# A change to a kernel

A Trainium2 kernel in Tile. Each change is traced through the code before it is run; then its result is given, and at the end why.

## The inputs

From the reference program:

~~~python
D_MODEL = 1024
BATCH = 1
SEQ = 256
DEPTH = 1
MLA_HEADS = 8
MLA_NOPE = 64
MLA_ROPE = 32
MLA_QK = MLA_NOPE + MLA_ROPE
MLA_V = 64
MLA_W = MLA_HEADS * MLA_V
MLA_Q_RANK = 256
MLA_KV_RANK = 128
ROPE_THETA = 10000.0
Q_BLOCK = 128
RWKV_HEADS = 8
RWKV_N = 64
RWKV_W = RWKV_HEADS * RWKV_N
DECAY_LORA = 64
AAA_LORA = 64
GATE_LORA = 128
MIX_W = MLA_W + RWKV_W
MLA_IN = MLA_Q_RANK + MLA_KV_RANK + MLA_ROPE
RWKV_IN = 3 * RWKV_W + DECAY_LORA + AAA_LORA + GATE_LORA
IN_W = MLA_IN + RWKV_IN
N_GROUPS = 4
EXPERTS_PER_GROUP = 8
N_EXPERTS = N_GROUPS * EXPERTS_PER_GROUP
TOP_K = 2
D_EXPERT = 256
NORM_EPS = 1e-6
LNX_EPS = 64e-5
DEPTH_2 = 2
D_PLE = 256
D_POOL = 512
D_CONV = D_MODEL - D_POOL
POOL_WINDOWS = (2, 4, 8, 16)
N_POOL_GROUPS = len(POOL_WINDOWS)
POOL_GROUP_DIM = D_POOL // N_POOL_GROUPS
CONV_WIDTH = 31
D_IN_PROJ = D_POOL + 2 * D_CONV
D_FF_DENSE = 2816
N_EXPERTS_2 = 8
D_FF_EXPERT = 3584
N_DENSE = (DEPTH_2 + 1) // 2
N_MOE = DEPTH_2 // 2
LN_EPS = 1e-5
def setup_inputs(seed=0):
    out = dict(first_inputs(seed))
    for name, value in second_inputs(seed + 1).items():
        if name != "x":
            out[name + "_2"] = value
    return out
def setup_inputs(seed=0):
    import zlib
    import numpy as np
    out = dict(_drawn_inputs(seed))
    spreads = {}
    factors = {'g_cq': 39.512,
     'rw_k_k': 44.671,
     'rw_k_a': 3.895,
     'rw_lnx_g': 7.944,
     'rw_lnx_b': 34.814,
     'b_group': 39.959,
     'b_expert': 22.173,
     'pool_scale_2': 5.848,
     'conv_b_2': 6.229,
     'conv_ln_g_2': 21.887,
     'conv_ln_b_2': 24.998,
     'g_kn': 16.512,
     'g_ckv': 3.293,
     'g_qn': 3.153,
     'g_mla_out': 6.902,
     'g_ffn': 4.526}
    for name, (base, spread) in spreads.items():
        noise = np.random.default_rng([zlib.crc32(name.encode()), seed]).standard_normal(out[name].shape)
        drawn = base * np.exp(spread * noise) if base else spread * noise
        out[name] = __import__('jax').numpy.asarray(drawn.astype(out[name].dtype))
    for name, factor in factors.items():
        out[name] = (out[name] * factor).astype(out[name].dtype)
    return out
~~~

## The kernel

This version passes the check below. Parts that the changes do not touch are left out, as marked.

~~~python
import math
from contextlib import ExitStack
import concourse.bass as bass
import concourse.tile as tile
from concourse import mybir
from concourse.masks import make_identity
F32 = mybir.dt.float32
F32R = mybir.dt.float32r
I32 = mybir.dt.int32
U32 = mybir.dt.uint32
AF = mybir.ActivationFunctionType
ALU = mybir.AluOpType
AX = mybir.AxisListType
PSUM = bass.MemoryType.PSUM
ADD, SUB, MUL = ALU.add, ALU.subtract, ALU.mult
MAX, MIN, EQ = ALU.max, ALU.min, ALU.is_equal
P = 128
D = 1024
KC = D // P
NT = 2
TOK = 256
NEG = -1.0e30
INV_FREQ = [10000.0 ** (-i / 16.0) for i in range(16)]
# ... lines 24 to 26 left out
TWO_PI_INV = 1.0 / (2.0 * math.pi)
class Kern:
    def __init__(self, nc, tc, ctx):
        self.nc, self.tc, self.ctx = nc, tc, ctx
        self.n = 0
        self.const = ctx.enter_context(tc.tile_pool(name="const", bufs=1))
    def nm(self, s):
        self.n += 1
        return f"{s}_{self.n}"
    def psum(self, ctx, bufs=8, name="ps"):
        return ctx.enter_context(self.tc.tile_pool(name=name, bufs=bufs, space=PSUM))
    def ps(self, pool=None):
        return (pool or self.ps_pool).tile([P, 512], F32, tag="ps", name=self.nm("ps"))
    def t(self, pool, shape, dt=F32, tag=None, bufs=None):
        n = self.nm(tag or "t")
        if tag is None:
            tag = n
        kw = {} if bufs is None else {"bufs": bufs}
        return pool.tile(list(shape), dt, tag=tag, name=n, **kw)
    def c(self, shape, dt=F32):
        return self.t(self.const, shape, dt)
    def base_consts(self):
        nc = self.nc
        self.one = self.c([P, 1])
        nc.vector.memset(self.one, 1.0)
        self.ident = self.c([P, P])
        make_identity(nc, self.ident)
        self.ones = self.c([P, P])
        nc.gpsimd.memset(self.ones, 1.0)
        self.upper = self.c([P, P])
        nc.gpsimd.memset(self.upper, 1.0)
        nc.gpsimd.affine_select(out=self.upper, in_=self.upper, pattern=[[1, P]], compare_op=ALU.is_gt,
                                fill=0.0, base=0, channel_multiplier=-1)
    def stream_pools(self, ctx, raw=6, split=3, side="left"):
        tc = self.tc
        self.raw = ctx.enter_context(tc.tile_pool(name="raw", bufs=raw, reuse_waits="tile", side=side))
        self.spl = ctx.enter_context(tc.tile_pool(name="spl", bufs=split, reuse_waits="tile", side=side))
    def load(self, src, kc, n, room=None, queue=None):
        r = self.t(self.raw, [P, kc, n], F32, tag="raw") if room is None else room.rearrange("p (k n) -> p k n", k=kc)
        (queue or self.nc.sync).dma_start(r, src.rearrange("(k p) n -> p k n", p=P))
        return r
    def split(self, src, shape=None, hi=None, lo=None, parts=1):
        nc = self.nc
        if hi is None:
            shape = shape or list(src.shape)
            hi = self.t(self.spl, shape, F32R, tag="whi")
            lo = self.t(self.spl, shape, F32R, tag="wlo")
        parts = min(parts, src.shape[1]) if len(src.shape) > 2 else 1
        n = src.shape[1] // parts
        for i in range(parts):
            o = (slice(None), slice(i * n, (i + 1) * n))
            self.last = [nc.scalar.activation(hi[o], src[o], AF.Copy).ins, nc.vector.tensor_sub(lo[o], src[o], hi[o]).ins]
        return hi, lo
    def behind(self, after):
        ctx = ExitStack()
        for i in after or ():
            ctx.enter_context(self.tc.issue_after(i))
        return ctx
    def mm3(self, out, a, b, first, last):
        mm = self.nc.tensor.matmul
        mm(out, a[0], b[0], start=first, stop=False)
        mm(out, a[0], b[1], start=False, stop=False)
        mm(out, a[1], b[0], start=False, stop=last)
    def warm(self, func, after=None):
        src = self.one if after is None else after
        o = self.c([P, 1])
        self.nc.scalar.activation(o, src, func, scale=0.0, bias=self.one)
    def columns(self, pool, items, tmp):
        nc = self.nc
        out, group, rows = {}, [], 0
        groups = []
        for name, ap in items:
            n = ap.shape[0]
            if rows + n > P:
                groups.append((group, rows))
                group, rows = [], 0
            group.append((name, ap, rows, n))
            rows += n
        groups.append((group, rows))
        for group, rows in groups:
            st = self.t(tmp, [P, P], F32, tag="colst", bufs=3)
            for name, ap, r0, n in group:
                nc.sync.dma_start(st[r0:r0 + n, :], ap)
            ps = self.ps()
            nc.tensor.transpose(ps[:, :rows], st[:rows, :], self.ident[:rows, :rows])
            tab = self.t(pool, [P, P])
            nc.vector.tensor_copy(tab[:, :rows], ps[:, :rows])
            for name, ap, r0, n in group:
                out[name] = tab[:, r0:r0 + n]
        return out
    def rstd(self, pool, ss, n, eps, shape=None):
        nc = self.nc
        v = self.t(pool, list(ss.shape), F32, **(dict(tag="rstd", bufs=4) if ss.shape[1] < P else dict(tag="rstdw", bufs=1)))
        nc.vector.tensor_scalar(v, ss, 1.0 / n, eps, op0=MUL, op1=ADD)
        nc.vector.reciprocal(v, v)
        nc.scalar.activation(v, v, AF.Sqrt)
        return v
    def transpose_rows(self, rows, hi, lo, col=None, bias=None, full=None):
        nc = self.nc
        for c in range(KC):
# ... lines 127 to 137 left out
def mixer1(K, a, x, late, beside):
    nc, tc = K.nc, K.tc
    with ExitStack() as ctx:
        def open_pool(name, bufs=1, side="left"):
            cx = ctx.enter_context(ExitStack())
            p_ = cx.enter_context(tc.tile_pool(name=name, bufs=bufs, reuse_waits="tile", side=side))
            return cx, p_
        pool = open_pool("m1")[1]
        tmp = open_pool("m1t", 2)[1]
        ctxL, poolL = open_pool("m1L")
        ctxA, poolA = open_pool("m1A")
        tmpA = ctxA.enter_context(tc.tile_pool(name="m1At", bufs=2, reuse_waits="tile"))
        K.stream_pools(ctxA, 4, 3)
        K.ps_pool = K.psum(ctxA)
        T = lambda shape, dt=F32: K.t(pool, shape, dt)
        L = lambda shape, dt=F32: K.t(poolL, shape, dt)
        A = lambda shape, dt=F32: K.t(poolA, shape, dt)
        W = lambda shape, tag, dt=F32, bufs=None: K.t(tmp, shape, dt, tag=tag, bufs=bufs)
        WB = lambda shape, tag, dt=F32, bufs=None: K.t(tmpB, shape, dt, tag=tag, bufs=bufs)
        WC = lambda shape, tag, dt=F32, bufs=None: K.t(tmpC, shape, dt, tag=tag, bufs=bufs)
        WA = lambda shape, tag, dt=F32, bufs=None: K.t(tmpA, shape, dt, tag=tag, bufs=bufs)
        row = lambda ap: ap.rearrange("l (n p) -> (l n) p", p=P)
        cols = K.columns(pool, [("g_mix", row(a["g_mix"]))], tmp)
# ... lines 161 to 174 left out
        K.transpose_rows(xr, hT[0], hT[1], col=cols["g_mix"])
# ... lines 176 to 240 left out
        def feats(col0, width, each):
            for m in range(width // P):
                if m % 2 == 0:
                    w = K.split(early[0] if col0 == 1952 else w_in(col0 + m * P))
                ps = K.ps()
                for c in range(KC):
                    K.mm3(ps[:, :TOK], tuple(z[:, c, (m % 2) * P:(m % 2 + 1) * P] for z in w),
                          tuple(z[:, c, :] for z in hT), c == 0, c == KC - 1)
                each(m, ps[:, :TOK])
        def shifted(dst, ps, f):
            nc.scalar.activation(dst, ps, AF.Copy, scale=omu[:, f:f + 1])
            nc.vector.scalar_tensor_tensor(dst[:, 1:], ps[:, :TOK - 1], cols["mu"][:, f:f + 1], dst[:, 1:],
                                           op0=MUL, op1=ADD)
# ... lines 254 to 266 left out
        sg = A([P, NT, 512])
# ... lines 268 to 284 left out
        SC = -math.exp(-0.5)
# ... lines 286 to 303 left out
        nc.scalar.activation(gam, gam, AF.Exp, scale=SC)
        X = L([P, 4, NT, 6, 64])
        BK = L([P, 4, NT, 4, 64])
# ... lines 307 to 309 left out
        def r_each(m, ps):
            shifted(rr[:, m, :], ps, m)
            nc.vector.tensor_tensor(sl(X, m, 0, 1), nat(rr[:, m, :]), nat(ei[:, m, :]), op=MUL)
# ... lines 313 to 315 left out
        def k_each(m, ps):
            shifted(kr[:, m, :], ps, 4 + m)
            nc.scalar.activation(kk[:, m, :], kr[:, m, :], AF.Copy, scale=cols["k_k"][:, m:m + 1])
            sq = WA([P, TOK], "sq")
            nc.scalar.activation(sq, kk[:, m, :], AF.Square)
            nc.tensor.matmul(kn[32 * m:32 * m + 32, :TOK], bo[:, 48:80], sq, start=True, stop=True)
            ka = WA([P, TOK], "ka")
            nc.vector.tensor_scalar(ka, ag[:, m, :], cols["k_a"][:, m:m + 1], oka[:, m:m + 1], op0=MUL, op1=ADD)
            nc.vector.tensor_tensor(kr[:, m, :], kr[:, m, :], ka, op=MUL)
            nc.vector.tensor_tensor(sl(BK, m, 1, 2), nat(kr[:, m, :]), nat(ev[:, m, :]), op=MUL)
        feats(928, 512, k_each)
        def v_each(m, ps):
            f = 8 + m
            for t in range(NT):
                dst = X[:, m, t, 4:6, :].rearrange("p j s -> p (j s)")
                nc.scalar.activation(dst, ps[:, t * P:(t + 1) * P], AF.Copy, scale=omu[:, f:f + 1])
                lo_ = 1 - t
                nc.vector.scalar_tensor_tensor(dst[:, lo_:], ps[:, t * P + lo_ - 1:t * P + P - 1],
                                               cols["mu"][:, f:f + 1], dst[:, lo_:], op0=MUL, op1=ADD)
# ... lines 335 to 358 left out
        K.ps_pool = K.psum(ctx, 4, "ps1")
        ps_mla = K.psum(ctx, 4, "ps2")
        ctxC, poolC = open_pool("m1C")
        tmpC = ctxC.enter_context(tc.tile_pool(name="m1Ct", bufs=2, reuse_waits="tile"))
# ... lines 363 to 386 left out
        nc.scalar.activation(cos, ang, AF.Sin, scale=0.5)
# ... lines 388 to 410 left out
        SCALE = 96 ** -0.5
# ... lines 412 to 502 left out
        tmpB = ctxB.enter_context(tc.tile_pool(name="m1Bt", bufs=2, reuse_waits="tile", side="right"))
        hf = lambda j: slice(64 * j, 64 * j + 64)
        HG, GR = [], []
# ... lines 506 to 523 left out
        v4 = lambda z: z.rearrange("p (h s) -> p h s", h=4)
        def level(u, lev):
            o = WB([P, 4, P], "Hl", bufs=6)
            nc.gpsimd.tensor_tensor(o, HG[u[0]][:, 4 * u[1]:4 * u[1] + 4, :],
                                    lmask[:, lev, :].unsqueeze(1).to_broadcast([P, 4, P]), op=MUL)
            return o
        def each4(lhs, rhs, n=P):
            ps = K.ps()
            for h in range(4):
                nc.tensor.matmul(ps[:, h * n:(h + 1) * n], lhs[:, h, :], rhs(h), start=True, stop=True)
            return ps[:, :4 * n].rearrange("p (h s) -> p h s", h=4)
# ... lines 535 to 556 left out
        UV = [K.t(poolB, [P, 512]) for _ in range(4)]
        BKr = []
        TPT = K.t(poolB, [P, 4, 4, 64])
        Uv = [K.t(poolB, [P, 8, 64]) for _ in range(NT)]
        for t in range(NT):
# ... lines 562 to 573 left out
            VV = WB([P, 512], "Hl", bufs=6)
# ... lines 575 to 593 left out
        S = None
        for c in range(4):
# ... lines 596 to 634 left out
            if c < 3:
                S = S2
# ... lines 637 to 641 left out
        late_pool = lambda name, bufs: late.enter_context(tc.tile_pool(name=name, bufs=bufs, reuse_waits="tile", side="right"))
        poolD, tmpD = late_pool("m1D", 1), late_pool("m1Dt", 2)
        K.stream_pools(late, 2, 2, "right")
        WD = lambda shape, tag, dt=F32, bufs=None: K.t(tmpD, shape, dt, tag=tag, bufs=bufs)
# ... lines 646 to 697 left out
def iota_row(K, pool, n, base=0, dt=F32):
    nc = K.nc
    it = K.t(pool, [P, n], I32, tag=f"ioti{n}", bufs=1)
    nc.gpsimd.iota(it, pattern=[[1, n]], base=base, channel_multiplier=0)
    o = K.t(pool, [P, n], F32, tag=f"iotf{n}", bufs=1)
    nc.gpsimd.tensor_copy(o, it)
    return o
def top2(K, pool, vals, iota, n, scale=None):
    nc = K.nc
    W = lambda shape, tag, dt=F32: K.t(pool, shape, dt, tag=tag, bufs=2)
# ... lines 708 to 717 left out
        nc.vector.tensor_tensor(w1, w1, scale, op=MUL)
    nc.vector.tensor_tensor(w2, w1, d, op=MUL)
    return f8, w1, w2
def moe1_small(K, a, pool):
    nc = K.nc
    T = lambda shape: K.t(pool, shape)
    E = 32
# ... lines 725 to 733 left out
def moe1(K, a, x, wpool, small, cap=32):
    nc, tc = K.nc, K.tc
    E, F = 32, 256
    with ExitStack() as ctx:
        def open_pool(name, bufs=1):
            return ctx.enter_context(tc.tile_pool(name=name, bufs=bufs, reuse_waits="tile", side="right"))
        pool, tmp, more = open_pool("e1"), open_pool("e1t", 2), open_pool("e1w")
        T = lambda shape, dt=F32: K.t(pool, shape, dt)
        W = lambda shape, tag, dt=F32, bufs=None: K.t(tmp, shape, dt, tag=tag, bufs=bufs)
# ... lines 743 to 770 left out
        ps = K.ps()
# ... lines 772 to 816 left out
        ps = K.ps()
# ... lines 818 to 832 left out
        acc = [K.ps() for _ in range(4)]
# ... lines 834 to 908 left out
        ps = K.ps()
# ... lines 910 to 915 left out
        with tc.If(n > cap):
            tT = W([P, KC, TOK], "xg")
            for k in range(KC):
                ps = K.ps()
                for t in range(NT):
                    for i in range(2):
                        nc.tensor.matmul(ps[:, t * P:(t + 1) * P], xn[i].bitcast(F32)[:, t, k * P:(k + 1) * P], K.ident,
                                         start=(i == 0), stop=(i == 1))
                nc.vector.tensor_scalar(tT[:, k, :], ps[:, :TOK], gp[:, k:k + 1], None, op0=MUL)
            with tc.For_i(0, E, 1) as e:
# ... lines 926 to 930 left out
                for t in range(NT):
                    ps = K.ps()
                    for k in range(KC):
                        nc.tensor.matmul(ps, tT[:, k, t * P:(t + 1) * P], w[:, :, k, :], start=(k == 0), stop=(k == KC - 1))
                    sg, hid = W([P, F], "sg", bufs=1), W([P, F], "hid")
                    nc.scalar.activation(sg, ps[:, :F], AF.Silu)
                    nc.vector.tensor_tensor(hid.rearrange("q (k p) -> q p k", k=2), sg.rearrange("q (p k) -> q p k", k=2),
                                            ps[:, F:].rearrange("q (p k) -> q p k", k=2), op=MUL)
                    pt = K.ps()
                    for k in range(2):
                        nc.tensor.transpose(pt[:, k * P:(k + 1) * P], hid[:, k * P:(k + 1) * P], K.ident)
                    hT = W([P, 2, P], "hT")
                    nc.scalar.activation(hT, pt[:, :256].rearrange("p (k s) -> p k s", k=2), AF.Copy)
# ... lines 944 to 948 left out
                        nc.vector.scalar_tensor_tensor(o, ps, over[:, t, 0:1], o, op0=MUL, op1=ADD)
                sh = W([P, NT, E], "sh")
                nc.vector.tensor_copy(sh, over)
                nc.vector.tensor_copy(over[:, :, 0:E - 1], sh[:, :, 1:E])
ALPHA = 4.0 ** 0.25
PARTS = 4
EX = 60
class Block2:
    def __init__(self, K, a, x):
        self.K, self.a, self.x = K, a, x
    def room(self, pool, xg_bufs):
        self.pool, self.xg_bufs = pool, xg_bufs
        self.pw = self.T([P, NT, D])
    def phase(self, name, f, *args):
        with self.K.tc.tile_pool(name=name, bufs=2, reuse_waits="tile") as self.tmp:
            f(*args)
    def T(self, shape, dt=F32):
        return self.K.t(self.pool, shape, dt)
    def W(self, shape, tag, dt=F32, bufs=None):
        return self.K.t(self.tmp, shape, dt, tag=tag, bufs=bufs)
    def pair(self, shape=(P, KC, TOK)):
        return tuple(self.K.t(self.pool, list(shape), F32R, tag=tag) for tag in ("xTh", "xTl"))
    def params(self, pool):
        with self.K.tc.tile_pool(name="pst", bufs=2, side="right") as tmp:
            self.params_(pool, tmp)
    def params_(self, pool, tmp):
        K, a = self.K, self.a
        row = lambda ap: ap.rearrange("l (n p) -> (l n) p", p=P)
        self.cols = K.columns(pool, [
            ("scale", row(a["pool_scale_2"])), ("cb", row(a["conv_b_2"])), ("lg", row(a["conv_ln_g_2"])),
            ("lb", row(a["conv_ln_b_2"]))] + [
            (f"w{l}", a["conv_w_2"][l].rearrange("j (c p) -> (j c) p", p=P)) for l in range(2)], tmp)
    def pads(self):
        K, nc = self.K, self.K.nc
        self.rc = self.W([P, 4, TOK], "rc", bufs=1)
        cnt = iota_row(K, self.tmp, 16, base=1)
        for g in range(4):
            nc.gpsimd.memset(self.rc[:, g, 16:], 1.0 / (2 << g))
            nc.gpsimd.tensor_scalar(self.rc[:, g, :16], cnt, float(2 << g), None, op0=MIN)
        nc.vector.reciprocal(self.rc[:, :, :16], self.rc[:, :, :16])
        self.vpad = self.W([P, 4 * (TOK + 30)], "vpad", bufs=1).rearrange("p (m t) -> p m t", m=4)
        nc.gpsimd.memset(self.vpad[:, :, 0:30], 0.0)
        self.upad = self.W([P, 4 * (TOK + 30)], "upad", bufs=1)[:, :4 * (TOK + 16)].rearrange("p (m t) -> p m t", m=4)
        nc.gpsimd.memset(self.upad[:, :, 0:16], 0.0)
    def rows_T(self, hl, tiles=range(NT)):
        K, nc = self.K, self.K.nc
        for t in tiles:
            for q in range(2):
                ps = K.ps()
                for c in range(4):
                    cc = 4 * q + c
                    nc.tensor.transpose(ps[:, c * P:(c + 1) * P], self.x[:, t, cc * P:(cc + 1) * P], K.ident)
                o = lambda z: z[:, 4 * q:4 * q + 4, t * P:(t + 1) * P]
                K.split(ps.rearrange("p (c t) -> p c t", c=4), hi=o(hl[0]), lo=o(hl[1]))
    def feat(self, hl, wh, m, ps):
        K = self.K
        k0 = 0
        total = sum(w[0].shape[1] for w in wh)
        for w in wh:
            for c in range(w[0].shape[1]):
                K.mm3(ps, tuple(z[:, c, m * P:(m + 1) * P] for z in w), tuple(z[:, k0 + c, :] for z in hl),
                      k0 + c == 0, k0 + c == total - 1)
            k0 += w[0].shape[1]
    def quarter(self, src, q, h):
        return self.K.split(self.K.load(src[q * 512:(q + 1) * 512, h * 512:(h + 1) * 512], 4, 512), parts=PARTS)
    def rows_out(self, hl, src, acc, halves=(0, 1), ahead={}, hook=None):
        K = self.K
        after, ws = None, {}
        for q in halves:
            for t, h in ((0, 0), (0, 1), (1, 0), (1, 1)) if q else ((0, 0), (1, 0), (0, 1), (1, 1)):
                if (q, h) not in ws:
                    with K.behind(after):
                        ws[q, h] = ahead[q, h] if (q, h) in ahead else self.quarter(src, q, h)
                for c in range(4):
                    cc = 4 * q + c
                    K.mm3(acc[t][h], tuple(z[:, cc % z.shape[1], t * P:(t + 1) * P] for z in hl),
                          tuple(z[:, c, :] for z in ws[q, h]), cc == 0, cc == KC - 1)
                if hook:
                    hook()
                    hook, after = None, K.last
    def norm(self, acc, gname, bname, l, tags=("lng", "lnb"), size=D, bufs=1):
        K, nc, a, x = self.K, self.K.nc, self.a, self.x
        gb = [self.W([P, size], tag, bufs=bufs)[:, :D] for tag in tags]
        nc.scalar.dma_start(gb[0], a[gname][l:l + 1, :].to_broadcast([P, D]))
        nc.scalar.dma_start(gb[1], a[bname][l:l + 1, :].to_broadcast([P, D]))
        for t in range(NT):
            st = self.W([P, 2, 6], "bst")
            for h in range(2):
                o = x[:, t, h * 512:(h + 1) * 512]
                if acc is not None:
                    nc.vector.scalar_tensor_tensor(o, o, ALPHA, acc[t][h], op0=MUL, op1=ADD)
                nc.vector.bn_stats(st[:, h, :], o)
            mv = self.W([P, 2], "mv")
            nc.vector.bn_aggr(mv, st.rearrange("p a b -> p (a b)"))
            rs = K.rstd(self.tmp, mv[:, 1:2], 1, 1e-5)
            o = x[:, t, :]
            nc.vector.scalar_tensor_tensor(o, o, mv[:, 0:1], gb[0], op0=SUB, op1=MUL)
            nc.vector.scalar_tensor_tensor(o, o, rs, gb[1], op0=MUL, op1=ADD)
    def mixer(self, l):
        K, nc, a, x = self.K, self.K.nc, self.a, self.x
        col = lambda n, m: self.cols[n][:, 4 * l + m:4 * l + m + 1]
        self.pads()
        xT = self.pair()
        self.rows_T(xT)
        win = a["w_in_2"][l]
        blk = lambda c0: [K.split(K.load(win[q * 512:(q + 1) * 512, c0:c0 + 512], 4, 512), parts=PARTS) for q in range(2)]
        taps = lambda m, j: self.cols[f"w{l}"][:, 4 * j + m:4 * j + m + 1]
        w = blk(0)
        cat = [self.W([P, 4, TOK], tag, F32R, 1) for tag in ("cath", "catl")]
        pw = self.W([P, 4 * TOK], "cbtl", bufs=1)[:, :2 * TOK].rearrange("p (a d) -> p a d", a=4)
        nc.scalar.dma_start(pw, a["pool_w_2"][l].rearrange("g c d -> c g d"))
        ds = []
        for m in range(4):
            ps = K.ps()
            self.feat(xT, w, m, ps[:, :TOK])
            u = self.upad[:, m, :]
            nc.scalar.activation(u[:, 16:], ps[:, :TOK], AF.Copy)
            s0 = u
            for q in range(m + 1):
                s1 = self.W([P, TOK + 16], "win", bufs=2)
                nc.gpsimd.tensor_copy(s1[:, 0:1 << q], s0[:, 0:1 << q])
                nc.gpsimd.tensor_tensor(s1[:, 1 << q:], s0[:, 1 << q:], s0[:, :TOK + 16 - (1 << q)], op=ADD)
                s0 = s1
            d = self.W([P, TOK], "pd", bufs=4)
            nc.gpsimd.tensor_tensor(d, s0[:, 16:], self.rc[:, m, :], op=MUL)
            nc.gpsimd.tensor_tensor(d, d, u[:, 16:], op=SUB)
            ds.append(d)
        wg, wv = blk(1024), blk(512)
        y = self.W([P, 4, TOK], "cy", bufs=1)
        for m in range(4):
            pg, pv = K.ps(), K.ps()
            self.feat(xT, wg, m, pg[:, :TOK])
            self.feat(xT, wv, m, pv[:, :TOK])
            sg = self.W([P, TOK], "sgate", bufs=1)
            nc.scalar.activation(sg, pg[:, :TOK], AF.Sigmoid)
            v = self.vpad[:, m, :]
            nc.vector.tensor_tensor(v[:, 30:], sg, pv[:, :TOK], op=MUL)
        on_v = (31, 31, 21, 0)
        for j in range(31):
            for m in range(4):
                if j < on_v[m]:
                    v = self.vpad[:, m, j:j + TOK]
                    if j == 0:
                        nc.vector.tensor_scalar(y[:, m, :], v, taps(m, 0), col("cb", m), op0=MUL, op1=ADD)
                    else:
                        nc.vector.scalar_tensor_tensor(y[:, m, :], v, taps(m, j), y[:, m, :], op0=MUL, op1=ADD)
        for m in range(2, 4):
            ps = K.ps()
            n = on_v[m]
            for j in range(n, 31):
                if (j - n) % 16 == 0:
                    diag = self.W([P, 16, P], "diag", bufs=2)
                i = (j - n) % 16
                nc.scalar.activation(diag[:, i, :], K.ident, AF.Copy, scale=taps(m, j))
                nc.tensor.matmul(ps[:, :TOK], diag[:, i, :], self.vpad[:, m, j:j + TOK], start=(j == n), stop=(j == 30))
            if n:
                nc.vector.tensor_tensor(y[:, m, :], ps[:, :TOK], y[:, m, :], op=ADD)
            else:
                nc.scalar.activation(y[:, m, :], ps[:, :TOK], AF.Identity, bias=col("cb", m))
        ps = K.ps()
        for m in range(4):
            nc.tensor.matmul(ps[:, :TOK], K.ones, y[:, m, :], start=(m == 0), stop=(m == 3))
        sq = self.W([P, 4, TOK], "rc", bufs=1)
        for m in range(4):
            nc.vector.scalar_tensor_tensor(y[:, m, :], ps[:, :TOK], -1.0 / 512, y[:, m, :], op0=MUL, op1=ADD)
            nc.scalar.activation(sq[:, m, :], y[:, m, :], AF.Square)
        ps = K.ps()
        for m in range(4):
            nc.tensor.matmul(ps[:, :TOK], K.ones, sq[:, m, :], start=(m == 0), stop=(m == 3))
        rs = K.rstd(self.tmp, ps[:, :TOK], 512, 1e-5)
        for m in range(4):
            ps = K.ps()
            nc.tensor.matmul(ps[:, :TOK], pw[:, m, :], ds[m], start=True, stop=True)
            nc.scalar.activation(cat[0][:, m, :], ps[:, :TOK], AF.Copy, scale=col("scale", m))
            nc.vector.scalar_tensor_tensor(cat[1][:, m, :], ps[:, :TOK], col("scale", m), cat[0][:, m, :], op0=MUL, op1=SUB)
        acc = [[K.ps() for _ in range(2)] for _ in range(NT)]
        wo = {(0, h): self.quarter(a["w_out_2"][l], 0, h) for h in range(2)}
        self.rows_out(cat, a["w_out_2"][l], acc, (0,), wo)
        sp = K.t(self.pool, [P, KC, TOK], F32R, tag="xTl")
        sp = (sp[:, 0:4, :], sp[:, 4:8, :])
        for m in range(4):
            nc.vector.tensor_tensor(y[:, m, :], y[:, m, :], rs, op=MUL)
            nc.scalar.activation(y[:, m, :], y[:, m, :], AF.Silu, scale=col("lg", m), bias=col("lb", m))
            K.split(y[:, m, :], hi=sp[0][:, m, :], lo=sp[1][:, m, :])
        products = self.ple_part(l)
        w = [K.split(K.load(a["conv_pw_2"][l], 4, 512), parts=PARTS)]
        cat = [self.W([P, 4 * TOK], tag, F32R, 1).rearrange("p (c t) -> p c t", c=4) for tag in ("cbth", "cbtl")]
        for m in range(4):
            ps = K.ps()
            self.feat(sp, w, m, ps[:, :TOK])
            K.split(ps[:, :TOK], hi=cat[0][:, m, :], lo=cat[1][:, m, :])
        self.rows_out(cat, a["w_out_2"][l], acc, (1,))
        products(0)
        products(1)
        self.norm(acc, "ln1_g_2", "ln1_b_2", l, ("upad", "vpad"), 4 * (TOK + 30))
        self.xT = self.pair()
        for t in range(NT):
            self.rows_T(self.xT, (t,))
            self.after = K.last
    def ple_part(self, l):
        K, nc, a = self.K, self.K.nc, self.a
# ... lines 1150 to 1153 left out
        pT = (pT[:, 0:2, :], pT[:, 2:4, :])
        for c in range(2):
            ps = K.ps()
            for t in range(NT):
                nc.tensor.transpose(ps[:, t * P:(t + 1) * P], pr[t][:, c * P:(c + 1) * P], K.ident)
            K.split(ps[:, :TOK], hi=pT[0][:, c, :], lo=pT[1][:, c, :])
        hl = [self.W([P, 2, D], "diag", F32R, 2) for _ in range(2)]
        w = K.split(K.load(a["ple_w_2"][l], 2, D), hi=hl[0], lo=hl[1], parts=2)
        def products(t):
            for h in range(2):
                ps = K.ps()
                for c in range(2):
                    K.mm3(ps, tuple(z[:, c, t * P:(t + 1) * P] for z in pT),
                          tuple(z[:, c, h * 512:(h + 1) * 512] for z in w), c == 0, c == 1)
                nc.scalar.activation(self.pw[:, t, h * 512:(h + 1) * 512], ps, AF.Copy)
        return products
    def ple(self, l, out=None):
        K, nc, a, x = self.K, self.K.nc, self.a, self.x
        xT = self.pair()
        acc = [[K.ps() for _ in range(2)] for _ in range(NT)]
        self.rows_T(xT, (0,))
        self.rows_out(xT, a["ple_gate_w_2"][l], acc, hook=lambda: self.rows_T(xT, (1,)))
        for t in range(NT):
            for h in range(2):
                g = self.W([P, 512], "pg")
                nc.scalar.activation(g, acc[t][h], AF.Sigmoid)
                nc.vector.tensor_tensor(g, g, self.pw[:, t, h * 512:(h + 1) * 512], op=MUL)
                o = x[:, t, h * 512:(h + 1) * 512]
                nc.vector.tensor_tensor(o, o, g, op=ADD)
                if out is not None:
                    nc.sync.dma_start(out[0, t * P:(t + 1) * P, h * 512:(h + 1) * 512], o)
    def dense(self):
        K, nc, a = self.K, self.K.nc, self.a
        xT, after = self.xT, self.after
        acc = [[K.ps() for _ in range(2)] for _ in range(NT)]
        nf = 2816 // P
        todo = None
        for f in range(nf + 1):
            u, m = divmod(f, 2)
            if f < nf:
                if m == 0:
                    c0 = u * 256
                    w1 = [K.split(K.load(a["dense_w1_2"][0, :, c0:c0 + 256], KC, 256))]
                    w3 = [K.split(K.load(a["dense_w3_2"][0, :, c0:c0 + 256], KC, 256))]
                ps = K.ps()
                self.feat(xT, w1, m, ps[:, :TOK])
# ... lines 1200 to 1217 left out
    def moe(self, cap=P):
        K, nc, tc, a, x = self.K, self.K.nc, self.K.tc, self.a, self.x
        E, NS = 8, 7
# ... lines 1221 to 1228 left out
        ps = K.ps()
# ... lines 1230 to 1252 left out
        ps = K.ps()
# ... lines 1254 to 1269 left out
        ps = K.ps()
# ... lines 1271 to 1280 left out
        def gather(hots, n, g):
            for k in range(KC):
                ps = K.ps()
                for i in range(2):
                    for t in range(NT):
                        nc.tensor.matmul(ps[:, i * n:(i + 1) * n], xs[i][:, t, k * P:(k + 1) * P], hots(t),
                                         start=(t == 0), stop=(t == NT - 1))
                nc.scalar.activation(g[0][:, k, :n], ps[:, :n], AF.Copy)
                nc.vector.tensor_copy(g[1][:, k, :n], ps[:, n:2 * n])
        count = [0]
        def load(src, kc, n):
            i = count[0]
            count[0] += 1
            if i in early:
                return early[i]
            return K.load(src, kc, n, spare(i) if i % 7 > 4 and i < EX else None)
        def half(src, g, off, s):
            c0 = s * 512
            ps = K.ps()
            for q in range(2):
                w = K.split(load(src[q * 512:(q + 1) * 512, c0:c0 + 512], 4, 512))
                for c in range(4):
                    cc = 4 * q + c
                    K.mm3(ps, tuple(z[:, cc, off:off + P] for z in g), tuple(z[:, c, :] for z in w),
                          cc == 0, cc == KC - 1)
            return ps
        def hidden(pg, pu):
            sg, hd = self.W([P, 512], "sg", bufs=1), self.W([P, 512], "hd")
            nc.scalar.activation(sg, pg, AF.Silu)
            nc.vector.tensor_tensor(hd, sg, pu, op=MUL)
            return hd
        def turned(hd):
            pt = K.ps()
            for c in range(4):
                nc.tensor.transpose(pt[:, c * P:(c + 1) * P], hd[:, c * P:(c + 1) * P], K.ident)
            hT = (self.W([P, 512], "hTh", F32R), self.W([P, 512], "hTl", F32R))
            return K.split(pt, hi=hT[0], lo=hT[1])
        def down(w2, hT, acc, s):
            c0 = s * 512
            for q in range(2):
                w = K.split(load(w2[c0 + q * 256:c0 + (q + 1) * 256, :], 2, D))
                for h in range(2):
                    for c in range(2):
                        cc = 2 * q + c
                        K.mm3(acc[h], tuple(z[:, cc * P:(cc + 1) * P] for z in hT),
                              tuple(z[:, c, h * 512:(h + 1) * 512] for z in w),
                              s == 0 and cc == 0, s == NS - 1 and cc == 3)
        def finish(acc, hotT, weight, last=False):
            for h in range(2):
                d = K.split(acc[h]) if last else K.split(acc[h], hi=self.W([P, 512], "dh", F32R, 1), lo=self.W([P, 512], "dl", F32R, 1))
                for t in range(NT):
                    ps = K.ps()
                    for i in range(2):
                        nc.tensor.matmul(ps, hotT[:, t, :], d[i], start=(i == 0), stop=(i == 1))
                    o = x[:, t, h * 512:(h + 1) * 512]
                    nc.vector.scalar_tensor_tensor(o, ps, weight(t), o, op0=MUL, op1=ADD)
        def transposed(hots):
            ps = K.ps()
            for t in range(NT):
                nc.tensor.transpose(ps[:, t * P:(t + 1) * P], hots(t).bitcast(F32), K.ident)
            hotT = self.W([P, NT, P], "hotT", F32R)
            nc.vector.tensor_copy(hotT, ps[:, :TOK].rearrange("p (t q) -> p t q", t=2))
            return hotT
        def pair_of(e):
            h = self.W([P, NT, 2, P], "hot", F32R)
            for t in range(NT):
                for i in range(2):
                    nc.vector.tensor_scalar(h[:, t, i, :], slots, slot[:, t, e + i:e + i + 1], None, op0=EQ)
            g = tuple(self.W([P, KC * TOK], tag, F32R, self.xg_bufs).rearrange("p (k t) -> p k t", k=KC) for tag in ("xgh", "xgl"))
            gather(lambda t: h[:, t].rearrange("p e s -> p (e s)"), 2 * P, g)
            return g, h
# ... lines 1352 to 1375 left out
        with tc.If(n > cap):
            for r0 in range(cap, TOK, P):
                sl, cb, ci = self.W([P, NT, E], "fsl", bufs=1), self.W([P, NT, E], "fcb", bufs=1), self.W([P, E], "fci", F32, 1)
                nc.vector.tensor_scalar(sl, slot, -float(r0), None, op0=ADD)
                nc.vector.tensor_copy(cb, comb)
                nc.vector.tensor_copy(ci, cnt)
                with tc.For_i(0, E, 1) as e:
# ... lines 1383 to 1385 left out
                    with tc.If(ne_ > r0):
                        h2 = self.W([P, NT, 2, P], "hot", F32R)[:, :, 0, :]
                        for t in range(NT):
                            nc.vector.tensor_scalar(h2[:, t, :], iota, sl[:, t, 0:1], None, op0=EQ)
                        g = tuple(self.W([P, KC * TOK], tag, F32R, self.xg_bufs).rearrange("p (k t) -> p k t", k=KC) for tag in ("xgh", "xgl"))
                        gather(lambda t: h2[:, t, :], P, g)
                        hotT = transposed(lambda t: h2[:, t, :])
                        pick = lambda n_: a[n_][0, bass.ds(e, 1)].rearrange("e k f -> (e k) f")
                        acc = [K.ps() for _ in range(2)]
                        for s in range(NS):
                            hd = hidden(half(pick("exp_w1_2"), g, 0, s), half(pick("exp_w3_2"), g, 0, s))
                            down(pick("exp_w2_2"), turned(hd), acc, s)
                        finish(acc, hotT, lambda t: cb[:, t, 0:1])
                    for z, shp in ((sl, [P, NT, E]), (cb, [P, NT, E])):
                        s2 = self.W(shp, "fsh", bufs=2)
                        nc.vector.tensor_copy(s2, z)
                        nc.vector.tensor_copy(z[:, :, 0:E - 1], s2[:, :, 1:E])
                    s3 = self.W([P, E], "fs3", bufs=1)
                    nc.vector.tensor_copy(s3, ci)
                    nc.vector.tensor_copy(ci[:, 0:E - 1], s3[:, 1:E])
        self.norm(None, "ln2_g_2", "ln2_b_2", 1, ("xgh", "xgl"), KC * TOK, self.xg_bufs)
def whole(tc, a, out):
    nc = tc.nc
    with ExitStack() as ctx:
        K = Kern(nc, tc, ctx)
        x = K.c([P, NT, D])
        for t in range(NT):
            nc.sync.dma_start(x[:, t, :], a["x"][0, t * P:(t + 1) * P, :])
        K.base_consts()
        B = Block2(K, a, x)
        b2c = ctx.enter_context(tc.tile_pool(name="b2c", bufs=1))
        with ExitStack() as late:
            small = []
            def beside():
                B.params(b2c)
                small.extend(moe1_small(K, a, b2c))
            w_out = mixer1(K, a, x, late, beside)
            K.ps_pool = K.psum(ctx)
            c1 = ctx.enter_context(ExitStack())
            wpool = c1.enter_context(tc.tile_pool(name="wp", bufs=5, reuse_waits="tile"))
            w_out()
        moe1(K, a, x, wpool, small)
        c1.close()
        with ExitStack() as c2:
            pool = c2.enter_context(tc.tile_pool(name="b2", bufs=1, reuse_waits="tile"))
            K.stream_pools(c2, 6, 4)
            B.room(pool, 2)
            for l in range(2):
                B.phase(f"mix{l}", B.mixer, l)
                if l == 0:
                    B.phase("ffn", B.dense)
                else:
                    B.phase("moe", B.moe)
                B.phase(f"ple{l}", B.ple, l, out if l else None)
_INS = ['x', 'positions', 'g_mix', 'w_in', 'g_cq', 'w_uq', 'g_ckv', 'w_uk', 'w_uv', 'g_qn', 'g_kn', 'g_mla_out',
# ... lines 1441 to 1445 left out
_OUT = ((1, 256, 1024), 'float32')
def kernel(**inputs):
# ... lines 1448 to 1452 left out
    for name in _INS:
        a = _np.ascontiguousarray(inputs[name])
        arrays[f"in_{name}_dram"] = a
        args[name] = nc.dram_tensor(f"in_{name}_dram", a.shape, mybir.dt.from_np(a.dtype), kind="ExternalInput").ap()
    dt = mybir.dt.from_np(_np.dtype(_OUT[1]))
    out = nc.dram_tensor("out_0_dram", _OUT[0], dt, kind="ExternalOutput").ap()
# ... lines 1459 to 1463 left out
~~~

## The check

Each version is built for the chip and then run in the instruction-level simulator with its race detector on. The run must end, and the outputs must be finite and agree with the reference within bounds. A version can fail by a data race, a semaphore race, a deadlock, NaN or inf, wrong values, a read of memory that it has not written, or a refusal by the build. The simulator fills memory that was never written with NaN and refuses most reads of bytes that still belong to an earlier tile. Tile gives a tile its slot at its first write; tiles of one tag take their slots in the order in which the code first writes them, while other ready work may be reordered; a deadlock over slots is found when the kernel is built. The race detector takes semaphore waits and drains, with what follows from them, as order. Queue order serves between TensorE's matmuls and transposes, except in the row-tile case below; on another engine it does not order a compute instruction's write after an earlier compute instruction's read, whatever the distance. It also counts as data races, when nothing orders them, two engines on one PSUM bank and 32-partition quadrant, reads included; two matmuls from different row tiles of one tiling mode into one bank and quadrant; and two Pool instructions in which different Q7 cores both read or both write the same 16 partitions, the cores being counted from each operand's start partition. A wait on an engine's compute instruction covers its earlier compute instructions. Most reads of SBUF or PSUM bytes last written under another tensor's name are refused, padding included.

## Change 1, to the kernel above

~~~diff
--- before.py
+++ after.py
@@ -952,6 +952,11 @@
                 nc.vector.tensor_copy(over[:, :, 0:E - 1], sh[:, :, 1:E])
 ALPHA = 4.0 ** 0.25
 PARTS = 4
+CV = 1
+NV = 3
+V4B = 2
+WHO = "avapavapavapavap"
+ORD = (0, 1, 2, 3)
 EX = 60
 class Block2:
     def __init__(self, K, a, x):
@@ -977,7 +982,30 @@
         self.cols = K.columns(pool, [
             ("scale", row(a["pool_scale_2"])), ("cb", row(a["conv_b_2"])), ("lg", row(a["conv_ln_g_2"])),
             ("lb", row(a["conv_ln_b_2"]))] + [
-            (f"w{l}", a["conv_w_2"][l].rearrange("j (c p) -> (j c) p", p=P)) for l in range(2)], tmp)
+            (f"w{l}", a["conv_w_2"][l, :, 0:P]) for l in range(2)], tmp)
+        cw = K.columns(tmp, [(f"w{l}", a["conv_w_2"][l].rearrange("j (c p) -> (j c) p", p=P)) for l in range(2)], tmp)
+        nc = K.nc
+        self.taps = []
+        for l in range(2):
+            w = cw[f"w{l}"].rearrange("p (j m) -> p m j", m=4)
+            tap = K.t(pool, [P, NV, 8, 4])
+            nc.gpsimd.memset(tap[96:128, :, 7, :], 0.0)
+            for g in range(4):
+                i = slice(32 * g, 32 * g + 32)
+                ps = K.ps()
+                for r in range(4):
+                    for m in range(NV):
+                        n = 8 if r < 3 else 7
+                        nc.tensor.matmul(ps[32 * r:32 * r + 32, 8 * m:8 * m + n], K.ident[i, i], w[i, CV + m, r:31:4],
+                                         start=True, stop=True)
+                v = ps[:, :8 * NV].rearrange("p (m q) -> p m q", m=NV)
+                nc.vector.tensor_copy(tap[:96, :, :, g], v[:96])
+                nc.vector.tensor_copy(tap[96:, :, :7, g], v[96:, :, :7])
+            self.taps.append(tap)
+        self.id32 = K.t(pool, [P, 32])
+        for r in range(4):
+            i = slice(32 * r, 32 * r + 32)
+            nc.vector.tensor_copy(self.id32[i, :], K.ident[i, i])
     def pads(self):
         K, nc = self.K, self.K.nc
         self.rc = self.W([P, 4, TOK], "rc", bufs=1)
@@ -986,9 +1014,7 @@
             nc.gpsimd.memset(self.rc[:, g, 16:], 1.0 / (2 << g))
             nc.gpsimd.tensor_scalar(self.rc[:, g, :16], cnt, float(2 << g), None, op0=MIN)
         nc.vector.reciprocal(self.rc[:, :, :16], self.rc[:, :, :16])
-        self.vpad = self.W([P, 4 * (TOK + 30)], "vpad", bufs=1).rearrange("p (m t) -> p m t", m=4)
-        nc.gpsimd.memset(self.vpad[:, :, 0:30], 0.0)
-        self.upad = self.W([P, 4 * (TOK + 30)], "upad", bufs=1)[:, :4 * (TOK + 16)].rearrange("p (m t) -> p m t", m=4)
+        self.upad = self.W([P, 4 * (TOK + 16)], "upad", bufs=1).rearrange("p (m t) -> p m t", m=4)
         nc.gpsimd.memset(self.upad[:, :, 0:16], 0.0)
     def rows_T(self, hl, tiles=range(NT)):
         K, nc = self.K, self.K.nc
@@ -1026,9 +1052,9 @@
                 if hook:
                     hook()
                     hook, after = None, K.last
-    def norm(self, acc, gname, bname, l, tags=("lng", "lnb"), size=D, bufs=1):
+    def norm(self, acc, gname, bname, l, tags=("lng", "lnb"), sizes=(D, D), bufs=1):
         K, nc, a, x = self.K, self.K.nc, self.a, self.x
-        gb = [self.W([P, size], tag, bufs=bufs)[:, :D] for tag in tags]
+        gb = [self.W([P, n], tag, bufs=bufs)[:, :D] for tag, n in zip(tags, sizes)]
         nc.scalar.dma_start(gb[0], a[gname][l:l + 1, :].to_broadcast([P, D]))
         nc.scalar.dma_start(gb[1], a[bname][l:l + 1, :].to_broadcast([P, D]))
         for t in range(NT):
@@ -1052,7 +1078,7 @@
         self.rows_T(xT)
         win = a["w_in_2"][l]
         blk = lambda c0: [K.split(K.load(win[q * 512:(q + 1) * 512, c0:c0 + 512], 4, 512), parts=PARTS) for q in range(2)]
-        taps = lambda m, j: self.cols[f"w{l}"][:, 4 * j + m:4 * j + m + 1]
+        taps = self.cols[f"w{l}"]
         w = blk(0)
         cat = [self.W([P, 4, TOK], tag, F32R, 1) for tag in ("cath", "catl")]
         pw = self.W([P, 4 * TOK], "cbtl", bufs=1)[:, :2 * TOK].rearrange("p (a d) -> p a d", a=4)
@@ -1073,38 +1099,54 @@
             nc.gpsimd.tensor_tensor(d, s0[:, 16:], self.rc[:, m, :], op=MUL)
             nc.gpsimd.tensor_tensor(d, d, u[:, 16:], op=SUB)
             ds.append(d)
+        def diagonals(m):
+            dg = self.W([P, 32, 32], "dg", bufs=2)
+            nc.vector.tensor_tensor(dg, self.id32.unsqueeze(1).to_broadcast([P, 32, 32]),
+                                    self.taps[l][:, m - CV].rearrange("p q g -> p (q g)").unsqueeze(2).to_broadcast([P, 32, 32]),
+                                    op=MUL)
+            return dg.rearrange("p (q g) c -> p q g c", q=8)
+        dg = [diagonals(m) for m in (1, 2)]
         wg, wv = blk(1024), blk(512)
-        y = self.W([P, 4, TOK], "cy", bufs=1)
-        for m in range(4):
+        y = self.W([P, 4 * TOK], "cy", bufs=1).rearrange("p (m t) -> p m t", m=4)
+        v4 = []
+        for m in ORD:
             pg, pv = K.ps(), K.ps()
             self.feat(xT, wg, m, pg[:, :TOK])
             self.feat(xT, wv, m, pv[:, :TOK])
             sg = self.W([P, TOK], "sgate", bufs=1)
             nc.scalar.activation(sg, pg[:, :TOK], AF.Sigmoid)
-            v = self.vpad[:, m, :]
-            nc.vector.tensor_tensor(v[:, 30:], sg, pv[:, :TOK], op=MUL)
-        on_v = (31, 31, 21, 0)
-        for j in range(31):
-            for m in range(4):
-                if j < on_v[m]:
-                    v = self.vpad[:, m, j:j + TOK]
-                    if j == 0:
-                        nc.vector.tensor_scalar(y[:, m, :], v, taps(m, 0), col("cb", m), op0=MUL, op1=ADD)
-                    else:
-                        nc.vector.scalar_tensor_tensor(y[:, m, :], v, taps(m, j), y[:, m, :], op0=MUL, op1=ADD)
-        for m in range(2, 4):
-            ps = K.ps()
-            n = on_v[m]
-            for j in range(n, 31):
-                if (j - n) % 16 == 0:
-                    diag = self.W([P, 16, P], "diag", bufs=2)
-                i = (j - n) % 16
-                nc.scalar.activation(diag[:, i, :], K.ident, AF.Copy, scale=taps(m, j))
-                nc.tensor.matmul(ps[:, :TOK], diag[:, i, :], self.vpad[:, m, j:j + TOK], start=(j == n), stop=(j == 30))
-            if n:
-                nc.vector.tensor_tensor(y[:, m, :], ps[:, :TOK], y[:, m, :], op=ADD)
-            else:
-                nc.scalar.activation(y[:, m, :], ps[:, :TOK], AF.Identity, bias=col("cb", m))
+            vp = self.W([P, TOK + 30], "vpad", bufs=2) if m else self.W([P, TOK + 30], "vpad0", bufs=1)
+            nc.gpsimd.memset(vp[:, 0:30], 0.0)
+            nc.vector.tensor_tensor(vp[:, 30:], sg, pv[:, :TOK], op=MUL)
+            if m == 0:
+                v0 = vp
+            if m >= CV:
+                v = self.W([P, 4 * (TOK + 28)], "v4", bufs=V4B).rearrange("p (g t) -> p g t", g=4)
+                k = 0
+                for g in range(4):
+                    for r in range(4):
+                        n = TOK + 28 if r < 3 else TOK + 24
+                        o, i_ = v[32 * r:32 * r + 32, g, :n], vp[32 * g:32 * g + 32, r:r + n]
+                        if WHO[k] == "a":
+                            nc.scalar.activation(o, i_, AF.Copy)
+                        else:
+                            (nc.vector if WHO[k] == "v" else nc.gpsimd).tensor_copy(o, i_)
+                        k += 1
+                v4.append(v)
+        nc.vector.tensor_scalar(y[:, 0, :], v0[:, 0:TOK], taps[:, 0:1], col("cb", 0), op0=MUL, op1=ADD)
+        for j in range(1, 31):
+            nc.vector.scalar_tensor_tensor(y[:, 0, :], v0[:, j:j + TOK], taps[:, j:j + 1], y[:, 0, :],
+                                           op0=MUL, op1=ADD)
+        for m in range(NV):
+            ps = K.ps()
+            for q in range(8):
+                k = P if q < 7 else 96
+                for g in range(4):
+                    nc.tensor.matmul(ps[32 * g:32 * g + 32, :TOK], dg[m][:k, q, g, :], v4[m][:k, g, 4 * q:4 * q + TOK],
+                                     start=(q == 0), stop=(q == 7))
+            nc.scalar.activation(y[:, CV + m, :], ps[:, :TOK], AF.Identity, bias=col("cb", CV + m))
+            if m == 0:
+                dg.append(diagonals(3))
         ps = K.ps()
         for m in range(4):
             nc.tensor.matmul(ps[:, :TOK], K.ones, y[:, m, :], start=(m == 0), stop=(m == 3))
@@ -1140,7 +1182,7 @@
         self.rows_out(cat, a["w_out_2"][l], acc, (1,))
         products(0)
         products(1)
-        self.norm(acc, "ln1_g_2", "ln1_b_2", l, ("upad", "vpad"), 4 * (TOK + 30))
+        self.norm(acc, "ln1_g_2", "ln1_b_2", l, ("upad", "cy"), (4 * (TOK + 16), 4 * TOK))
         self.xT = self.pair()
         for t in range(NT):
             self.rows_T(self.xT, (t,))
@@ -1157,14 +1199,18 @@
             for t in range(NT):
                 nc.tensor.transpose(ps[:, t * P:(t + 1) * P], pr[t][:, c * P:(c + 1) * P], K.ident)
             K.split(ps[:, :TOK], hi=pT[0][:, c, :], lo=pT[1][:, c, :])
-        hl = [self.W([P, 2, D], "diag", F32R, 2) for _ in range(2)]
-        w = K.split(K.load(a["ple_w_2"][l], 2, D), hi=hl[0], lo=hl[1], parts=2)
+        hi = [self.W([P, 32, 32], "dg", F32R, 2).rearrange("p q c -> p (q c)") for _ in range(2)]
+        lo = [self.W([P, 4 * (TOK + 28)], "v4", F32R, V4B)[:, :D] for _ in range(2)]
+        w = K.load(a["ple_w_2"][l], 2, D)
+        for c in range(2):
+            K.split(w[:, c, :], hi=hi[c], lo=lo[c])
+        w = (hi, lo)
         def products(t):
             for h in range(2):
                 ps = K.ps()
                 for c in range(2):
                     K.mm3(ps, tuple(z[:, c, t * P:(t + 1) * P] for z in pT),
-                          tuple(z[:, c, h * 512:(h + 1) * 512] for z in w), c == 0, c == 1)
+                          tuple(z[:, h * 512:(h + 1) * 512] for z in (w[0][c], w[1][c])), c == 0, c == 1)
                 nc.scalar.activation(self.pw[:, t, h * 512:(h + 1) * 512], ps, AF.Copy)
         return products
     def ple(self, l, out=None):
@@ -1403,7 +1449,7 @@
                     s3 = self.W([P, E], "fs3", bufs=1)
                     nc.vector.tensor_copy(s3, ci)
                     nc.vector.tensor_copy(ci[:, 0:E - 1], s3[:, 1:E])
-        self.norm(None, "ln2_g_2", "ln2_b_2", 1, ("xgh", "xgl"), KC * TOK, self.xg_bufs)
+        self.norm(None, "ln2_g_2", "ln2_b_2", 1, ("xgh", "xgl"), (KC * TOK,) * 2, self.xg_bufs)
 def whole(tc, a, out):
     nc = tc.nc
     with ExitStack() as ctx:
~~~

### Trace

1. Hunks in order.
   - Constants `CV, NV, V4B, WHO, ORD`.
   - `params_`: `cols` keeps 31 rows per layer. A second `columns` call goes into `pst`. 24 small matmul groups write `ps`, `tap` tiles are copied out, and `id32` is added.
   - `pads`: `vpad` goes and `upad` becomes 4*272 wide.
   - `norm`: `sizes` per tag.
   - `mixer`: the convolution moves to `dg` (2 slots), `v4` (2 slots), `vpad` (2) and `vpad0` (1).
   - `norm` call: tags `upad`, `cy`.
   - `ple_part`: weights move into `dg` and `v4` slots.
   - `moe`: `sizes` pair.

2. `columns` shapes. Four 8-row items make 32 rows, plus 31 and 31 gives 94, so one group fits under 128. The second call has 124 rows per layer; 124+124 exceeds 128, so there are two groups. 124 = 31*4 suits `"p (j m) -> p m j"`. `taps[:, j:j+1]` is then chunk 0, tap j, as the new vector loop reads it.

3. Tap matmuls. `r:31:4` gives 0..28 (8), 1..29 (8), 2..30 (8), 3..27 (7), matching `n = 8 if r < 3 else 7`. The output is `ps[32r+c, 8m+q] = w[32g+c, CV+m, 4q+r]`. Do different row tiles meet in one bank and quadrant? The row tile is g, and `ps = K.ps()` sits inside the g loop, so one bank sees one row tile. A reused bank waits for its vector readers, which waited for the matmuls. Each matmul is alone with `start=True`, so the cleared bits harm nothing.

4. Is every byte of `tap` written? The vector copies `tap[:96]` for all q and `tap[96:]` for q<7. The remaining piece, `tap[96:128, :, 7, :]`, has `memset(..., 0.0)`. The copies read `v[:96]` with q to 7 and `v[96:]` with q to 6, all written by step 3. `id32` is filled for all four quadrants. Closed.

5. `diagonals(m)`: `dg[32r+c', q, g, c] = id32[.., c] * tap[.., q, g]`. Both inputs start at partition 0, so the hang of differing quadrants that the Trainium skill describes for VectorE does not arise. Zero-step broadcasts are reads only.

6. `v4` extents. r=0..2 has n=284, and r+n is at most 286, the width of `vp`. r=3 has n=280 and ends at 283. Matmul q=0 reads 0..255; q=6 reads 24..279 on 128 partitions, and r=3 holds 280; q=7 reads 28..283 on `k = 96`, leaving r=3 out. No unwritten bytes are read. `vp[:, 0:30]` comes from the memset and 30..285 from the vector product.

7. Arithmetic. The sum over r of `tap[32r+c,q,g] * vp[32g+c, 4q+r+t]`, then over q, covers taps 0..30 once. It lands on partition 32g+c, and the bias is added through `AF.Identity`. The old form gives the same sum. Operands stay F32.

8. PSUM accumulation. q is outer and g inner, with four column tiles open in one bank. The PSUM page of the Trainium skill says `first_mm` clears bits per bank and written quadrant, so `start=(q == 0)` for g=1 spares quadrant 0. All begin at row 0, including k=96, so the row tile does not change. The scalar engine reads the bank only after stop, through the tracked dependency.

9. Does `v4` with 2 slots deadlock? Three tiles (m=1,2,3) are written before the code's first matmul on `v4[0]`. The third one's first write waits for the m=0 group of the last loop. That group needs `dg[0]`, `v4[0]` and a `ps` slot. The earlier `ps` tiles of that tag are pg and pv of m=3, whose readers are the sigmoid and the product into `vp`. `vp` for m=3 needs the slot of m=1, freed by the m=1 copies, which do not wait on the third `v4`. So the group is ready work, runs ahead, and frees the slot. `dg(3)` waits for `dg(1)` after the same group. No cycle.

10. Slots in `ple_part`. The `dg` tiles of `hi` follow dg(2), dg(3); the `v4` tiles of `lo` follow those of m=2, 3. All are released by the convolution matmuls. `split` of a 2-D source takes `parts = 1` and writes 1024 columns, all that `z[:, h*512:...]` reads. `lo` is 1136 wide, with the rest unread. The pair `(w[0][c], w[1][c])` is (hi, lo) as `mm3` expects.

11. `norm` tags. `cy` is 1024 wide in both uses; `y` is last read by `K.split(y[:, m, :])`, and the broadcast DMA waits for that release. `upad` is 1088 in both uses. `moe` passes a pair. Calls in the left-out part of `dense`, and tags in the left-out lines of `ple_part`, cannot be checked.

12. Space in the mix pool. Removed: 4576 + 16384 + 224 = 21184 bytes. Added: 8192 + 9088 + 2288 + 1144 = 20712. It shrinks.

13. Pool copies. `WHO[k]` is "p" for k=3,7,11,15, so r=3. Inputs start at 32g and outputs at 96. Counted from each start, core 0 writes 96..111 of `v`, while the full-width `memset(vp[:, 0:30])` has core 6 there. The bytes that the memset and a copy share are columns 3..29 of the same `vp`; this read after write is a tracked dependency. The four copies read disjoint partitions and write disjoint `g` columns. The m=3 memset reuses the m=1 slot and waits for its readers.

14. Is the m=2 memset ordered against the m=1 copies? It takes a fresh slot and shares no bytes with them, yet both write partitions 96..127 through different cores. Nothing printed adds a wait there. If the detector counts partitions without regard to bytes and nothing orders the two, this is a race; if overlap of bytes is needed, it is none. The Trainium skill's GPSIMD page names only a Pool read of partitions that another core wrote in the preceding instruction, meaning stale bytes, and that case is tracked. The `tap[96:128]` memset has the same standing.

15. Cross-quadrant copies on scalar and vector have one SBUF input of 32 partitions starting at 0, 32, 64 or 96. They write disjoint blocks of `v`, which the matmuls await.

16. Weighing. Values, extents, slots and PSUM order all close. The riskiest new access is the Pool copy `v[96:128, g, :280]` from `vp[32g:...]` beside full-width memsets. Its shared bytes are closed by the tracked dependency on `nc.gpsimd.memset(vp[:, 0:30], 0.0)`, and the core rule of step 14 stays the main doubt. The forecast is a pass, with a data race as the alternative.

Verdict before the run: it passes the check (chance of passing: 57 in 100).

### Result

The version passed the check.

## Why change 1 passed

A near version was refused by the build:

~~~text
ValueError: Not enough space for pool "e1w" with 16 kb per partition, max_allocated=0 in MemoryType.SB. There was 15.53125 kb per partition left
  Pool allocated at kernel.py:739
  line 1501, in kernel: whole(tc, args, out)
  line 1450, in whole: with ExitStack() as ctx:
~~~

From that version to this one (the hunks that bear on the fault; 13 others are left out):

~~~diff
--- before.py
+++ after.py
@@ -983,9 +983,10 @@
             ("scale", row(a["pool_scale_2"])), ("cb", row(a["conv_b_2"])), ("lg", row(a["conv_ln_g_2"])),
             ("lb", row(a["conv_ln_b_2"]))] + [
-            (f"w{l}", a["conv_w_2"][l].rearrange("j (c p) -> (j c) p", p=P)) for l in range(2)], tmp)
+            (f"w{l}", a["conv_w_2"][l, :, 0:P]) for l in range(2)], tmp)
+        cw = K.columns(tmp, [(f"w{l}", a["conv_w_2"][l].rearrange("j (c p) -> (j c) p", p=P)) for l in range(2)], tmp)
         nc = K.nc
         self.taps = []
         for l in range(2):
-            w = self.cols[f"w{l}"].rearrange("p (j m) -> p m j", m=4)
+            w = cw[f"w{l}"].rearrange("p (j m) -> p m j", m=4)
             tap = K.t(pool, [P, NV, 8, 4])
             nc.gpsimd.memset(tap[96:128, :, 7, :], 0.0)
~~~

The tight place is SBUF while `moe1` runs: the near version's `open_pool("e1w")` needed 16 kb (16384 bytes) and had 15.53125 kb (15904), 480 short. The message gives this rule: the build refuses a pool that does not fit.

Pool `b2c` is still open then, because `whole` enters it before `moe1`; the `mix` phase pools are not yet open. In the near version `cols` kept all 124 tap rows per layer. With the 32 other rows, `columns` formed groups of 32, 124 and 124, so three tables of 512 bytes stayed in `b2c`. If its `NV` and `id32` are those of this version, which the printed hunk does not show, two `tap` tiles of 3*8*4*4 = 384 bytes and `id32` of 128 came on top: 1536 + 896 = 2432.

This version keeps only `a["conv_w_2"][l, :, 0:P]` in `pool`: 32 + 31 + 31 = 94 rows, one table. The full rows go through `cw = K.columns(tmp, ...)` into `pst`, which closes when `params` returns. `b2c` holds 512 + 896 = 1408 of these bytes, 1024 fewer than the near version and 128 fewer than the old 1536. By the message's figure, `e1w` has 544 bytes to spare, if the hunks left out change no other space that is open then.

The 31 kept columns per layer suffice because vector taps remain for chunk 0 alone; the others read `self.taps`.

On a chip. No chip run of this version is shown, and a pass in the simulator leaves that open.

The trace in hindsight. No step decided the space question that the near version failed on. Step 2 had the key count, one group under 128 rows, but did not turn it into bytes. Step 12's sums hold, yet it covers only the mix pool, which is not open during `moe1`; `b2c` was never totalled.

One false number: step 1's "24 small matmul groups". Each matmul has start and stop set, and 2 layers * 4 g * 4 r * 3 m gives 96, in 8 `ps` tiles.

Steps 3 to 10 hold against the printed lines. Step 11 left the hidden part of `dense` and of `ple_part` open; the pass shows no break there. Step 14's doubt is settled for this run: the detector reported nothing on the Pool copies and memsets.

To carry over. When a change adds tiles to a pool that stays open across later phases, total that pool's bytes against the phase with the largest pools, not only the phase that uses the tiles; in `columns`, the row grouping sets how many 512-byte tables stay.
